# Ordering of the residual-row, norm-parameter and weight loads on the sync queue of the merge and first layer-norm phase

A Trainium2 kernel in raw Bass, reviewed for correctness before it was run.

## The reference

~~~python
import math
import jax, jax.numpy as jnp
from jax import lax
import numpy as np
D_MODEL = 1024
BATCH = 1
SEQ = 1024
DEPTH = 1
DEC_BATCH = 1
DEC_SEQ = 32
PAST_LEN = 256
CHUNK = 64
Q_BLOCK = 128
SB_HEADS = 8
SB_HEAD_DIM = 64
SB_WIDTH = SB_HEADS * SB_HEAD_DIM
MLA_HEADS = 8
MLA_NOPE_DIM = 64
MLA_ROPE_DIM = 32
MLA_V_DIM = 64
MLA_Q_LORA = 384
MLA_KV_LORA = 256
MLA_WIDTH = MLA_HEADS * MLA_V_DIM
ROPE_THETA = 10000.0
PEER_HEADS = 8
PEER_N_KEYS = 128
PEER_N_EXPERTS = PEER_N_KEYS * PEER_N_KEYS
PEER_TOPK = 16
PEER_KEY_DIM = 256
PEER_HALF = PEER_KEY_DIM // 2
PEER_BLOCK = 128
ALPHA = (2.0 * DEPTH) ** 0.25
BETA = (8.0 * DEPTH) ** -0.25
EPS = 1e-5
NEG_INF = -1e30
IN_SIZES = (SB_WIDTH, SB_WIDTH, SB_WIDTH, MLA_Q_LORA, MLA_KV_LORA, MLA_ROPE_DIM, D_MODEL, D_MODEL)
IN_SPLITS = tuple(int(s) for s in np.cumsum(IN_SIZES)[:-1])
IN_WIDTH = int(sum(IN_SIZES))
kernel_name = "hybrid_stickbreak_mla_peer_stream_step"
def layer_norm(x, g, b):
    xf = x.astype(jnp.float32)
    mu = jnp.mean(xf, axis=-1, keepdims=True)
    var = jnp.mean(jnp.square(xf - mu), axis=-1, keepdims=True)
    return ((xf - mu) * lax.rsqrt(var + EPS) * g.astype(jnp.float32) + b.astype(jnp.float32)).astype(x.dtype)
def rms_norm(x, g):
    xf = x.astype(jnp.float32)
    ms = jnp.mean(jnp.square(xf), axis=-1, keepdims=True)
    return (xf * lax.rsqrt(ms + EPS) * g.astype(jnp.float32)).astype(x.dtype)
def rope(x, pos):
    half = x.shape[-1] // 2
    inv = ROPE_THETA ** (-jnp.arange(half, dtype=jnp.float32) / half)
    ang = pos.astype(jnp.float32)[:, None] * inv[None, :]
    shape = (ang.shape[0],) + (1,) * (x.ndim - 3) + (half,)
    cos = jnp.cos(ang).reshape(shape).astype(x.dtype)
    sin = jnp.sin(ang).reshape(shape).astype(x.dtype)
    x1, x2 = x[..., :half], x[..., half:]
    return jnp.concatenate([x1 * cos - x2 * sin, x1 * sin + x2 * cos], axis=-1)
def sweep_queries(attend, q_arrays, q_pos):
    tq = q_pos.shape[0]
    if tq <= Q_BLOCK or tq % Q_BLOCK != 0:
        return attend(*q_arrays, q_pos)
    nb = tq // Q_BLOCK
    def split(a):
        return jnp.swapaxes(a.reshape((a.shape[0], nb, Q_BLOCK) + a.shape[2:]), 0, 1)
    blocks = tuple(split(a) for a in q_arrays) + (q_pos.reshape(nb, Q_BLOCK),)
    out = lax.map(lambda args: attend(*args), blocks)
    out = jnp.swapaxes(out, 0, 1)
    return out.reshape((out.shape[0], tq) + out.shape[3:])
def stick_breaking_attend(q, k, v, q_pos, k_pos):
    z = jnp.einsum('bqhd,bkhd->bhqk', q, k, preferred_element_type=jnp.float32) * (SB_HEAD_DIM ** -0.5)
    causal = k_pos[None, :] < q_pos[:, None]
    log_beta = jax.nn.log_sigmoid(z)
    log_one_minus = jnp.where(causal, jax.nn.log_sigmoid(-z), 0.0)
    suffix = lax.cumsum(log_one_minus, axis=3, reverse=True) - log_one_minus
    a = jnp.where(causal, jnp.exp(log_beta + suffix), 0.0)
    return jnp.einsum('bhqk,bkhd->bqhd', a.astype(v.dtype), v)
def mla_attend(q_nope, q_pe, k_nope, k_pe, v, q_pos, k_pos):
    s = (jnp.einsum('bqhd,bkhd->bhqk', q_nope, k_nope, preferred_element_type=jnp.float32)
         + jnp.einsum('bqhr,bkr->bhqk', q_pe, k_pe, preferred_element_type=jnp.float32))
    s = s * ((MLA_NOPE_DIM + MLA_ROPE_DIM) ** -0.5)
    mask = (k_pos // CHUNK)[None, :] <= (q_pos // CHUNK)[:, None]
    p = jax.nn.softmax(jnp.where(mask, s, NEG_INF), axis=-1)
    return jnp.einsum('bhqk,bkhd->bqhd', p.astype(v.dtype), v)
def peer(h, peer_wq, peer_sub_keys, peer_u, peer_v):
    n = h.shape[0]
    nb = -(-n // PEER_BLOCK)
    hp = jnp.pad(h, ((0, nb * PEER_BLOCK - n), (0, 0))).reshape(nb, PEER_BLOCK, D_MODEL)
    def block(xb):
        q = (xb @ peer_wq).reshape(PEER_BLOCK, PEER_HEADS, 2, PEER_HALF)
        s = jnp.einsum('thcd,hckd->thck', q, peer_sub_keys, preferred_element_type=jnp.float32)
        s1, i1 = lax.top_k(s[:, :, 0], PEER_TOPK)
        s2, i2 = lax.top_k(s[:, :, 1], PEER_TOPK)
        cand_s = (s1[..., :, None] + s2[..., None, :]).reshape(PEER_BLOCK, PEER_HEADS, PEER_TOPK * PEER_TOPK)
        cand_i = (i1[..., :, None] * PEER_N_KEYS + i2[..., None, :]).reshape(PEER_BLOCK, PEER_HEADS, PEER_TOPK * PEER_TOPK)
        top_s, top_pos = lax.top_k(cand_s, PEER_TOPK)
        experts = jnp.take_along_axis(cand_i, top_pos, axis=-1)
        g = jax.nn.softmax(top_s, axis=-1).astype(xb.dtype)
        u = peer_u[experts]
        act = jax.nn.gelu(jnp.einsum('thkd,td->thk', u, xb), approximate=False)
        v = peer_v[experts]
        return jnp.einsum('thk,thkd->td', g * act, v)
    out = lax.map(block, hp).reshape(nb * PEER_BLOCK, D_MODEL)
    return out[:n]
def layer(x, q_pos, past, w_in, q_norm_g, w_uq, kv_norm_g, w_uk, w_uv, w_oa, w_ob, w_out,
          ln1_g, ln1_b, peer_wq, peer_sub_keys, peer_u, peer_v, ln2_g, ln2_b):
    b, t, _ = x.shape
    proj = x @ w_in
    sb_q, sb_k, sb_v, c_q, c_kv, k_r, g_a, g_b = jnp.split(proj, IN_SPLITS, axis=-1)
    sb_q = sb_q.reshape(b, t, SB_HEADS, SB_HEAD_DIM)
    sb_k = sb_k.reshape(b, t, SB_HEADS, SB_HEAD_DIM)
    sb_v = sb_v.reshape(b, t, SB_HEADS, SB_HEAD_DIM)
    q = (rms_norm(c_q, q_norm_g) @ w_uq).reshape(b, t, MLA_HEADS, MLA_NOPE_DIM + MLA_ROPE_DIM)
    q_nope = q[..., :MLA_NOPE_DIM]
    q_pe = rope(q[..., MLA_NOPE_DIM:], q_pos)
    ckv = rms_norm(c_kv, kv_norm_g)
    kpe = rope(k_r, q_pos)
    new_state = (sb_k, sb_v, ckv, kpe)
    if past is None:
        k_sb, v_sb, ckv_all, kpe_all = new_state
        k_pos = q_pos
    else:
        p_k, p_v, p_ckv, p_kpe = past
        k_sb = jnp.concatenate([p_k, sb_k], axis=1)
        v_sb = jnp.concatenate([p_v, sb_v], axis=1)
        ckv_all = jnp.concatenate([p_ckv, ckv], axis=1)
        kpe_all = jnp.concatenate([p_kpe, kpe], axis=1)
        k_pos = jnp.concatenate([jnp.arange(p_k.shape[1], dtype=jnp.int32), q_pos])
    tk = ckv_all.shape[1]
    k_nope = (ckv_all @ w_uk).reshape(b, tk, MLA_HEADS, MLA_NOPE_DIM)
    v_mla = (ckv_all @ w_uv).reshape(b, tk, MLA_HEADS, MLA_V_DIM)
    o_a = sweep_queries(lambda qb, pb: stick_breaking_attend(qb, k_sb, v_sb, pb, k_pos), (sb_q,), q_pos)
    o_b = sweep_queries(lambda qn, qe, pb: mla_attend(qn, qe, k_nope, kpe_all, v_mla, pb, k_pos),
                        (q_nope, q_pe), q_pos)
    merged = (jax.nn.sigmoid(g_a) * (o_a.reshape(b, t, SB_WIDTH) @ w_oa)
              + jax.nn.sigmoid(g_b) * (o_b.reshape(b, t, MLA_WIDTH) @ w_ob))
    h = layer_norm(ALPHA * x + merged @ w_out, ln1_g, ln1_b)
    ff = peer(h.reshape(b * t, D_MODEL), peer_wq, peer_sub_keys, peer_u, peer_v).reshape(b, t, D_MODEL)
    y = layer_norm(ALPHA * h + ff, ln2_g, ln2_b)
    return y, new_state
def setup_inputs(seed: int = 0) -> dict:
    key = jax.random.key(seed)
    ks = jax.random.split(key, 24)
    nrm = jax.random.normal
    f32 = jnp.float32
    w_in = jnp.concatenate([
        nrm(ks[0], (DEPTH, D_MODEL, 2 * SB_WIDTH), f32) * D_MODEL ** -0.5,
        nrm(ks[1], (DEPTH, D_MODEL, SB_WIDTH), f32) * (D_MODEL ** -0.5 * BETA),
        nrm(ks[2], (DEPTH, D_MODEL, IN_WIDTH - 3 * SB_WIDTH), f32) * D_MODEL ** -0.5,
    ], axis=-1)
    return {
        "x_prompt": nrm(ks[3], (BATCH, SEQ, D_MODEL), f32),
        "x_sample": nrm(ks[4], (DEC_BATCH, DEC_SEQ, D_MODEL), f32),
        "cache_sb_k": nrm(ks[5], (DEPTH, DEC_BATCH, PAST_LEN, SB_HEADS, SB_HEAD_DIM), f32),
        "cache_sb_v": nrm(ks[6], (DEPTH, DEC_BATCH, PAST_LEN, SB_HEADS, SB_HEAD_DIM), f32) * BETA,
        "cache_mla_ckv": nrm(ks[7], (DEPTH, DEC_BATCH, PAST_LEN, MLA_KV_LORA), f32),
        "cache_mla_kpe": nrm(ks[8], (DEPTH, DEC_BATCH, PAST_LEN, MLA_ROPE_DIM), f32),
        "w_in": w_in,
        "q_norm_g": 1.0 + 0.01 * nrm(ks[9], (DEPTH, MLA_Q_LORA), f32),
        "w_uq": nrm(ks[10], (DEPTH, MLA_Q_LORA, MLA_HEADS * (MLA_NOPE_DIM + MLA_ROPE_DIM)), f32) * MLA_Q_LORA ** -0.5,
        "kv_norm_g": 1.0 + 0.01 * nrm(ks[11], (DEPTH, MLA_KV_LORA), f32),
        "w_uk": nrm(ks[12], (DEPTH, MLA_KV_LORA, MLA_HEADS * MLA_NOPE_DIM), f32) * MLA_KV_LORA ** -0.5,
        "w_uv": nrm(ks[13], (DEPTH, MLA_KV_LORA, MLA_HEADS * MLA_V_DIM), f32) * (MLA_KV_LORA ** -0.5 * BETA),
        "w_oa": nrm(ks[14], (DEPTH, SB_WIDTH, D_MODEL), f32) * (SB_WIDTH ** -0.5 * BETA),
        "w_ob": nrm(ks[15], (DEPTH, MLA_WIDTH, D_MODEL), f32) * (MLA_WIDTH ** -0.5 * BETA),
        "w_out": nrm(ks[16], (DEPTH, D_MODEL, D_MODEL), f32) * (D_MODEL ** -0.5 * BETA),
        "ln1_g": 1.0 + 0.01 * nrm(ks[17], (DEPTH, D_MODEL), f32),
        "ln1_b": 0.01 * nrm(ks[18], (DEPTH, D_MODEL), f32),
        "peer_wq": nrm(ks[19], (DEPTH, D_MODEL, PEER_HEADS * PEER_KEY_DIM), f32) * D_MODEL ** -0.5,
        "peer_sub_keys": nrm(ks[20], (DEPTH, PEER_HEADS, 2, PEER_N_KEYS, PEER_HALF), f32) * PEER_HALF ** -0.5,
        "peer_u": nrm(ks[21], (DEPTH, PEER_N_EXPERTS, D_MODEL), f32) * D_MODEL ** -0.5,
        "peer_v": nrm(ks[22], (DEPTH, PEER_N_EXPERTS, D_MODEL), f32) * BETA,
        "ln2_g": 1.0 + 0.01 * nrm(ks[23], (DEPTH, D_MODEL), f32),
        "ln2_b": 0.01 * nrm(jax.random.fold_in(ks[23], 1), (DEPTH, D_MODEL), f32),
    }
def reference(x_prompt, x_sample, cache_sb_k, cache_sb_v, cache_mla_ckv, cache_mla_kpe,
              w_in, q_norm_g, w_uq, kv_norm_g, w_uk, w_uv, w_oa, w_ob, w_out, ln1_g, ln1_b,
              peer_wq, peer_sub_keys, peer_u, peer_v, ln2_g, ln2_b):
    past_len = cache_sb_k.shape[2]
    pos_prompt = jnp.arange(x_prompt.shape[1], dtype=jnp.int32)
    pos_sample = past_len + jnp.arange(x_sample.shape[1], dtype=jnp.int32)
    y_p, y_s = x_prompt, x_sample
    states_p, states_s = [], []
    for l in range(DEPTH):
        w = (w_in[l], q_norm_g[l], w_uq[l], kv_norm_g[l], w_uk[l], w_uv[l], w_oa[l], w_ob[l], w_out[l],
             ln1_g[l], ln1_b[l], peer_wq[l], peer_sub_keys[l], peer_u[l], peer_v[l], ln2_g[l], ln2_b[l])
        y_p, st_p = layer(y_p, pos_prompt, None, *w)
        past = (cache_sb_k[l], cache_sb_v[l], cache_mla_ckv[l], cache_mla_kpe[l])
        y_s, st_s = layer(y_s, pos_sample, past, *w)
        states_p.append(st_p)
        states_s.append(st_s)
    sb_k_p = jnp.stack([s[0] for s in states_p])
    sb_v_p = jnp.stack([s[1] for s in states_p])
    ckv_p = jnp.stack([s[2] for s in states_p])
    kpe_p = jnp.stack([s[3] for s in states_p])
    sb_k_s = jnp.stack([s[0] for s in states_s])
    sb_v_s = jnp.stack([s[1] for s in states_s])
    ckv_s = jnp.stack([s[2] for s in states_s])
    kpe_s = jnp.stack([s[3] for s in states_s])
    return (y_p, y_s, sb_k_p, sb_v_p, ckv_p, kpe_p, sb_k_s, sb_v_s, ckv_s, kpe_s)
_drawn_inputs = setup_inputs
def setup_inputs(seed=0):
    import zlib
    import numpy as np
    out = dict(_drawn_inputs(seed))
    spreads = {}
    factors = {'cache_sb_k': 4.814,
     'cache_sb_v': 2.985,
     'cache_mla_kpe': 2.955,
     'q_norm_g': 8.0,
     'kv_norm_g': 5.64,
     'ln2_g': 5.734,
     'ln2_b': 5.545}
    for name, (base, spread) in spreads.items():
        noise = np.random.default_rng([zlib.crc32(name.encode()), seed]).standard_normal(out[name].shape)
        drawn = base * np.exp(spread * noise) if base else spread * noise
        out[name] = __import__('jax').numpy.asarray(drawn.astype(out[name].dtype))
    for name, factor in factors.items():
        out[name] = (out[name] * factor).astype(out[name].dtype)
    return out
~~~

## The kernel before

This version failed with a data race:

~~~text
RaceCondition: Single-core race (core 0)
WRITE(h_stage1_2135) without proper synchronization with prior op READ(w_o4_182) which is PE instruction #646, but this WRITE is only synchronized with PE instructions through #639. The current op is SDMA packets on HWDGE queue of SP (qSPDynamicHW) engines 0,1,2,3,4,5,6,7,8,9,10,11,12,13,14,15 (#94 on engine 0).
Prior Instruction I-2286 :  PE Matmult wait:S[g_gated]>=8 out=[dt.float32@merge_ps0_0_set:[[512, 128], [1, 288]]] in=[dt.float32@sb_outT0_161_set:[[1152, 128], [1, 288]], dt.float32@w_o4_182_set:[[1024, 128], [1, 128]]] start_tensor_calc=True stop_tensor_calc=False tile_size=(128, 128) tile_position=(0, 0) 
Current Instruction I-2185 :  SP DMACopy out=[dt.float32@h_stage1_2135_set:[[1024, 128], [1, 1024]]] in=[dt.float32@in_x_set+131072:[[1024, 128], [1, 1024]]] queue=qSPDynamicHW mode=Copy oob_is_err=True cce_op=AluOpType.bypass single_packet=False ant_dge_precooked=True  update:S[xr_in1]+=16
~~~

Parts that the change does not touch are left out, as marked.

~~~python
from contextlib import ExitStack
import concourse.bass as bass
from concourse import mybir
F32 = mybir.dt.float32
BF16 = mybir.dt.bfloat16
U32 = mybir.dt.uint32
ALU = mybir.AluOpType
ACT = mybir.ActivationFunctionType
AX = mybir.AxisListType.X
P = 128
D = 1024
KC = D // P
SEQ, NEW, PAST = 1024, 32, 256
TOKENS = SEQ + NEW
TILES = SEQ // P
SAMPLE = TILES
HEADS, HD = 8, 64
SBW = HEADS * HD
QL, KVL, RD = 384, 256, 32
QC, VC = QL // P, KVL // P
MD = HD + RD
CHUNK = 64
PKEYS, TOPK, EXPERTS = 128, 16, 128 * 128
ET = EXPERTS // P
ALPHA = 2.0 ** 0.25
EPS = 1e-5
MLA_SCALE = float(MD) ** -0.5
FAR = -1.0e30
LOWEST = -3.0e38
GROUPS = ((0, 1, SAMPLE), (2, 3, 4), (5, 6, 7))
DENSE_TILES = (1, 2, 3)
DENSE = len(DENSE_TILES)
GATHERED = (0, SAMPLE, 4, 5, 6, 7)
EXP_LN = "natural_log_exp_and_others"
FG = 108512
SCORE_STAGES = 6
def rows_of(tile):
    return P if tile < TILES else NEW
class Memory:
    BASE = 16512
# ... lines 41 to 62 left out
def sems(nc, stack, *names, ids=None):
    return [stack.enter_context(nc.semaphore(n, num=None if ids is None else next(ids))) for n in names]
def banks(nc, stack, name, n):
    return [stack.enter_context(nc.psum_tensor(f"{name}{i}", [P, 512], F32)) for i in range(n)]
def hybrid_stream_step(nc, a):
    mem = Memory(nc)
    a["mla_keys"] = nc.dram_tensor("mla_keys", (MD, HEADS, SEQ), F32).ap()
    a["mla_values"] = nc.dram_tensor("mla_values", (SEQ, SBW), F32).ap()
    a["h_rows"] = nc.dram_tensor("h_rows", (TOKENS, D), F32).ap()
    a["peer_scores"] = nc.dram_tensor("peer_scores", ((TILES + 1) * HEADS, P, 2 * PKEYS), F32).ap()
    a["dense_hT"] = nc.dram_tensor("dense_hT", (P, KC, P * DENSE), F32).ap()
    a["sample_sums"] = nc.dram_tensor("sample_sums", (P, D), F32).ap()
# ... lines 75 to 141 left out
class Experts:
    RING, LAG = 9, 4
    NORM_AFTER = 10
    IDS = 192
    SLOTS, FLATS = 22, 8
    STAGE_OPS = (2, 4, 2, 3, 1, 2, 1, 1, 2, 1, 1, 1, 1)
    SOFTMAX_AFTER, INDEX_AFTER = 6, 12
    SHARES = (
# ... lines 150 to 599 left out
def project(nc, mem, a, m, f, g, bg, earlier):
    bg.begin(g.n, "project")
    with ExitStack() as s:
        W = g.width
# ... lines 604 to 606 left out
        NB = 8
# ... lines 608 to 620 left out
        N = len(plan)
# ... lines 622 to 624 left out
        acts = lambda b: sum(1 for n in range(last_of[b] + 1) if on_act[n])
        fixed_in, old_in, filled, copied, turned_by, rope_half, kpe_done, made, zeroed = sems(
            nc, s, "fixed_in", "old_keys_in", "p_filled", "p_copied", "p_turned", "p_rope_half", "kpe_done", "const_made", "zeros_set", ids=bg.ids)
        w_in = sems(nc, s, "w_in_a", "w_in_b", ids=bg.ids)
# ... lines 629 to 641 left out
        def _(sp):
# ... lines 643 to 645 left out
            for b, (col, width, kind) in enumerate(blocks):
                if b >= 2:
                    sp.wait_ge(filled, last_of[b - 2] + 1)
                if b == 0 and g.n > 0:
                    continue
# ... lines 651 to 712 left out
        def _(pe):
            seen = 0
            for n, (b, kind, col, j) in enumerate(plan):
# ... lines 716 to 731 left out
                for k in range(KC):
# ... lines 733 to 739 left out
                    else:
                        mm = nc.tensor.matmul(out[:, 0:W], w[b % 2][:, k, col:col + P], xT[:, k, :],
                                              start=(k == 0), stop=(k == KC - 1))
                mm.then_inc(filled, 1)
        @block.vector
        def _(dve):
            for n, (b, kind, col, j) in enumerate(plan):
                if kind == "r":
                    dve.wait_ge(fixed_in, 32 * len(g.runs))
                    dve.wait_ge(filled, n + 1)
                    nc.vector.tensor_tensor(turned[HD:MD, :], ps[n % NB][HD:MD, 0:W], f["cos"][HD:MD, :], ALU.mult).then_inc(rope_half, 1)
                    nc.vector.tensor_tensor(f["kpeT"][HD:MD, :], ps[n % NB][MD:MD + RD, 0:W], f["sin"][HD:MD, :], ALU.mult).then_inc(turned_by, 1)
# ... lines 752 to 756 left out
        def _(act):
            n = done = 0
            load(act, 1, 1)
            for e, (b, kind, col, j) in enumerate(plan):
                if e and b != plan[e - 1][0] and b + 1 < len(blocks):
                    act.wait_ge(filled, e)
                    load(act, b + 1, 1)
                if kind == "r":
                    bg.act((e + 1) / N)
                    continue
                act.wait_ge(filled, e + 1)
                src = ps[e % NB]
                if kind == "q":
# ... lines 770 to 793 left out
def stick_attend(nc, mem, a, m, f, g, bg, upto):
    bg.begin(g.n, "stick")
    with ExitStack() as s:
# ... lines 797 to 804 left out
        N = len(items)
        E, S, R, A = 4, 6, 8, 4
# ... lines 807 to 811 left out
        Z = 6
# ... lines 813 to 946 left out
def mla_project(nc, mem, a, m, f, g, bg):
    bg.begin(g.n, "mla_project")
    with ExitStack() as s:
# ... lines 950 to 962 left out
        NB = 6
        ps = banks(nc, s, f"mla_ps{g.n}_", NB)
        w_in, g_in, old_in, sq_done, ss_done, root_done, inv_done, normed, filled, copied, roped, turned, kpe_in, out_done = sems(
            nc, s, "uw_in", "gain_in", "old_mla_in", "sq_done", "ss_done", "log_done", "inv_done", "normed",
            "m_filled", "m_copied", "m_roped", "m_turned", "m_kpe", "m_out", ids=bg.ids)
# ... lines 968 to 980 left out
        N = len(plan)
# ... lines 982 to 1023 left out
        def _(pe):
# ... lines 1025 to 1030 left out
            for n, (kind, j, at, width) in enumerate(plan):
# ... lines 1032 to 1048 left out
                else:
                    for k in range(VC):
# ... lines 1051 to 1054 left out
                        else:
                            mm = nc.tensor.matmul(out[0:width, :], latent, w_uv[:, k, :], start=(k == 0), stop=(k == VC - 1))
                mm.then_inc(filled, 1)
        @block.scalar
        def _(act):
# ... lines 1060 to 1070 left out
            for n, (kind, j, at, width) in enumerate(plan):
                if kind != "s":
                    act.wait_ge(filled, n + 1)
                    if kind == "q":
                        nc.scalar.copy(f["mqT"][0:HD, j, :], ps[n % NB][0:HD, 0:W]).then_inc(copied, 1)
# ... lines 1076 to 1084 left out
        def _(dve):
# ... lines 1086 to 1091 left out
            for n, (kind, h, at, width) in enumerate(plan):
                if kind == "q":
                    dve.wait_ge(filled, n + 1)
                    if h:
                        dve.wait_ge(roped, h)
# ... lines 1097 to 1102 left out
def mla_attend(nc, mem, a, m, f, g, bg):
    bg.begin(g.n, "mla")
    with ExitStack() as s:
        items = [(i, h) for i in g.tiles for h in range(HEADS)]
        N = len(items)
# ... lines 1108 to 1120 left out
        sp = [s.enter_context(nc.psum_tensor(f"score_ps{i0 + i}", [P, 1024], F32)) for i in range(2)]
        tp = s.enter_context(nc.psum_tensor(f"probsT_ps{g.n}", [P, 1024], F32))
        op = s.enter_context(nc.psum_tensor(f"mla_out_ps{g.n}", [P, 512], F32))
        oT = s.enter_context(nc.psum_tensor(f"mla_outT_ps{g.n}", [P, 512], F32))
# ... lines 1125 to 1127 left out
        block = s.enter_context(nc.Block(no_gpsimd_drain=True))
        turn = lambda i: g.tiles.index(i)
        @block.sync
        def _(sp):
            for j in range(2):
                for x, w in enumerate((a["w_oa"], a["w_ob"])):
                    sp.dma_start(f["w_o"][j][:, x, :, :], w.rearrange("(k p) c -> p k c", p=P)[:, :, P * j:P * (j + 1)]).then_inc(m["wo0_in"][j], 16)
            for to, at, n in g.runs:
                sp.dma_start(f["gates"][0][:, :, to:to + n], a["gatesT"].rearrange("(g k p) t -> k p g t", g=2, p=P)[0][:, :, at:at + n]).then_inc(m["sig0_in"], 16)
            sp.wait_ge(m["mla_stored"], 32 * min(g.n + 1, len(GROUPS) - 1))
        @block.gpsimd
        def _(pool):
            bg.clear_last(pool)
            if g.n == 0:
                fill_zeros(pool, a, m, 1, 2)
                pool.wait_ge(m["zero_done"], 16 * (EXPERTS * P * DENSE // (P * 4096)))
            bg.pool()
        @block.tensor
        def _(pe):
            for t in range(N + 3):
                if t < N:
                    i, h = items[t]
                    r = rows_of(i)
                    first, nk, _ = keys_of(i)
                    if t >= 2:
                        pe.wait_ge(p_done, t - 1)
                    for c in range(0, nk, 512):
                        w = min(512, nk - c)
                        mm = nc.tensor.matmul(sp[t % 2][0:r, c:c + w], f["mqT"][0:MD, h, g.at[i]:g.at[i] + r],
                                              f["mkT"][0:MD, h, first + c:first + c + w], start=True, stop=True)
                    mm.then_inc(s_done, 1)
                n = t - 1
                if 0 <= n < N:
                    i, h = items[n]
                    r = rows_of(i)
                    pe.wait_ge(p_done, n + 1)
                    if n >= 1:
                        pe.wait_ge(t_copied, n)
                    for x, (off, rows, vt) in enumerate(keys_of(i)[2]):
                        mm = nc.tensor.transpose(tp[0:rows, P * x:P * x + r], p[n % 2][0:r, off:off + rows], m["ident"][0:r, 0:r])
                    mm.then_inc(t_done, 1)
                n = t - 2
                if 0 <= n < N:
                    i, h = items[n]
                    r = rows_of(i)
                    pe.wait_ge(t_copied, n + 1)
                    if h == 0 and turn(i) >= 1:
                        pe.wait_ge(on_done, turn(i))
                    tiles = keys_of(i)[2]
                    for x, (off, rows, vt) in enumerate(tiles):
                        mm = nc.tensor.matmul(op[0:r, HD * h:HD * (h + 1)], pT[n % 2][0:rows, P * x:P * x + r],
                                              f["mv"][0:rows, vt, HD * h:HD * (h + 1)], start=(x == 0), stop=(x == len(tiles) - 1),
                                              skip_group_check=True)
                    mm.then_inc(av_done, 1)
                n = t - 3
                if 0 <= n < N and items[n][1] == HEADS - 1:
                    i = items[n][0]
                    r = rows_of(i)
                    pe.wait_ge(on_done, turn(i) + 1)
                    if turn(i) >= 1:
                        pe.wait_ge(oT_copied, turn(i))
                    for x in range(4):
                        mm = nc.tensor.transpose(oT[:, P * x:P * x + r], on[turn(i) % 2][0:r, P * x:P * (x + 1)], m["ident"][0:r, 0:r])
                    mm.then_inc(oT_done, 1)
        @block.scalar
        def _(act):
            for t in range(N + 1):
                if t < N:
                    i, h = items[t]
                    r = rows_of(i)
                    nk = keys_of(i)[1]
                    act.wait_ge(nm_done, t + 1)
                    if t >= 2:
                        act.wait_ge(t_done, t - 1)
                    bg.exp_ln(act)
                    nc.scalar.activation(p[t % 2][0:r, 0:nk], sp[t % 2][0:r, 0:nk], ACT.Exp, bias=nm[0:r, t:t + 1],
                                         scale=MLA_SCALE, accum_out=rs[0:r, t:t + 1]).then_inc(p_done, 1)
                n = t - 1
                if n >= 0:
                    i, h = items[n]
                    r = rows_of(i)
                    tiles = keys_of(i)[2]
                    act.wait_ge(t_done, n + 1)
                    if n >= 2:
                        act.wait_ge(av_done, n - 1)
                    if i < TILES:
                        nc.scalar.copy(pT[n % 2][:, 0:P * len(tiles)], tp[:, 0:P * len(tiles)]).then_inc(t_copied, 1)
                    else:
                        nc.scalar.copy(pT[n % 2][0:NEW, 0:r], tp[0:NEW, 0:r])
                        for x in (1, 2):
                            ins = nc.scalar.copy(pT[n % 2][:, P * x:P * x + r], tp[:, P * x:P * x + r])
                            if x == 2:
                                ins.then_inc(t_copied, 1)
                bg.act((n + 1) / N)
        @block.vector
        def _(dve):
            cut = 0
            for t in range(N + 3):
                if t < N:
                    i, h = items[t]
                    r = rows_of(i)
                    nk = keys_of(i)[1]
                    dve.wait_ge(s_done, t + 1)
                    if i < TILES:
                        nc.vector.memset(sp[t % 2][0:CHUNK, nk - CHUNK:nk], FAR).then_inc(masked, 1)
                        cut += 1
                        dve.wait_ge(masked, cut)
                    nc.vector.reduce_max(mx[0:r, t:t + 1], sp[t % 2][0:r, 0:nk], AX).then_inc(max_done, 1)
                    dve.wait_ge(max_done, t + 1)
                    nc.vector.tensor_scalar(nm[0:r, t:t + 1], mx[0:r, t:t + 1], -MLA_SCALE, None, ALU.mult).then_inc(nm_done, 1)
                n = t - 2
                if 0 <= n < N and items[n][1] == HEADS - 1:
                    i = items[n][0]
                    r = rows_of(i)
                    dve.wait_ge(av_done, n + 1)
                    dve.wait_ge(p_done, n + 1)
                    at = slice(HEADS * turn(i), HEADS * (turn(i) + 1))
                    nc.vector.reciprocal(ri[0:r, at], rs[0:r, at]).then_inc(inv_done, 1)
                    dve.wait_ge(inv_done, turn(i) + 1)
                    nc.vector.tensor_tensor(on[turn(i) % 2][0:r, :].rearrange("p (h d) -> p h d", h=HEADS),
                                            op[0:r, :].rearrange("p (h d) -> p h d", h=HEADS),
                                            ri[0:r, at].unsqueeze(2).broadcast_to([r, HEADS, HD]), ALU.mult).then_inc(on_done, 1)
                n = t - 3
                if 0 <= n < N and items[n][1] == HEADS - 1:
                    i = items[n][0]
                    r = rows_of(i)
                    dve.wait_ge(oT_done, turn(i) + 1)
                    nc.vector.tensor_copy(f["obT"][:, :, g.at[i]:g.at[i] + r],
                                          oT[:].rearrange("p (x q) -> p x q", x=4)[:, :, 0:r]).then_inc(oT_copied, 1)
                bg.dve(min(1.0, (t + 1) / N))
def h_stores(groups, i):
    return sum((len(tiles) + 1 - i) // 2 for tiles in GROUPS[:groups])
def load_queries(engine, a, halves, h, arrived):
    rows = a["peer_wq"].rearrange("(k p) (h c) -> h p k c", p=P, h=HEADS)[h]
    for c in range(2):
        engine.dma_start(halves[c][:], rows[:, 4 * c:4 * c + 4, :]).then_inc(arrived, 16)
def merge_norm(nc, mem, a, m, f, g, bg):
    bg.begin(g.n, "merge")
    with ExitStack() as s:
        W, T = g.width, len(g.tiles)
        WB, GB = 5, 4
        wo, sig, w_out, gain, b = f["w_o"], f["gates"], f["w_out"], f["ln1_g"], f["ln1_b"]
        runs_before = sum(1 + (0 in tiles) for tiles in GROUPS[:g.n])
        part = [mem.at(f"gated{4 * g.n + i}", FG + 18432 + 1536 * i, [P, W]) for i in range(4)]
        x = [mem.at(f"h_stage{3 * g.n + i}", FG + at, [P, D]) for i, at in enumerate((4096, 8192, 0))]
        st = [mem.at(f"stats{3 * g.n + i}", FG + 99328 + 64 * i, [P, 16]) for i in range(T)]
        mp = banks(nc, s, f"merge_ps{g.n}_", 2)
        ps = banks(nc, s, f"out_ps{g.n}_", 2 * T)
        tp = [mp, ps[0:2], mp]
        filled, opened, gated, merged, out_filled, res_done, step, log_done, rstd_done, centred, h_done, turned, t_copied = sems(
            nc, s, "g_filled", "g_sigmoid", "g_gated", "g_merged", "n_filled", "n_res", "n_step", "n_log", "n_rstd", "n_centred",
            "h_done", "h_turned", "hT_copied", ids=bg.ids)
        sig_in = sems(nc, s, *[f"sig_in{i}" for i in range(GB)], ids=bg.ids)
        wo_in = sems(nc, s, *[f"wo_in{i}" for i in range(WB)], ids=bg.ids)
        out_in = sems(nc, s, *[f"w_out_in{i}" for i in range(KC // 2)], ids=bg.ids)
        x_in = sems(nc, s, *[f"xr_in{i}" for i in range(T)], ids=bg.ids)
        ln_in, = sems(nc, s, "ln1_in", ids=bg.ids)
        dense = [t for t in g.tiles if t in DENSE_TILES]
        after = {0: [], **{j: [(j - 1, n) for n in range(T)] for j in range(1, 5)}, 5: [(4, 0)], 6: [(5, 0), (4, 1)],
                 7: [(6, 0), (5, 1), (7, 0), (6, 1), (7, 1), (4, 2), (5, 2), (6, 2), (7, 2)]}
        share = lambda j: 0.93 * (j + 1) / KC
        block = s.enter_context(nc.Block(no_gpsimd_drain=True))
        @block.sync
        def _(sp):
            def load_w_o(j):
                if j >= WB:
                    sp.wait_ge(filled, j - WB + 1)
                for i, w in enumerate((a["w_oa"], a["w_ob"])):
                    sp.dma_start(wo[j % WB][:, i, :, :], w.rearrange("(k p) c -> p k c", p=P)[:, :, P * j:P * (j + 1)]).then_inc(wo_in[j % WB], 16)
            def load_gates(j):
                if j >= GB:
                    sp.wait_ge(gated, 2 * (j - GB + 1))
                for to, at, n in g.runs:
                    sp.dma_start(sig[j % GB][:, :, to:to + n], a["gatesT"].rearrange("(g k p) t -> k p g t", g=2, p=P)[j][:, :, at:at + n]).then_inc(sig_in[j % GB], 16)
            def load_w_out(k):
                sp.dma_start(w_out[:, k, :], a["w_out"].rearrange("(k p) c -> p k c", p=P)[:, k, :]).then_inc(out_in[k // 2], 16)
            def load_x(n):
                t = g.tiles[n]
                sp.dma_start(x[n][0:rows_of(t), :], a["x"][P * t:P * t + rows_of(t), :]).then_inc(x_in[n], 16)
            load_gates(1)
            load_w_o(2)
            load_gates(2)
            load_w_out(0)
            load_w_o(3)
            load_w_out(1)
            load_gates(3)
            load_w_o(4)
            load_w_out(2)
            for j in range(4, KC):
                load_gates(j)
                if j >= WB:
                    load_w_o(j)
                load_w_out(j - 1)
            load_w_out(KC - 1)
            load_x(0)
            load_x(1)
            sp.dma_start(gain[:], a["ln1_g"].partition_broadcast(P)).then_inc(ln_in, 16)
            sp.dma_start(b[:], a["ln1_b"].partition_broadcast(P)).then_inc(ln_in, 16)
            sp.wait_ge(filled, KC)
            load_x(2)
            sp.wait_ge(gated, 2 * KC)
            for h in range(2):
                load_queries(sp, a, f["wq"][h], h, m["wq_in"][h])
            sp.dma_start(f["sub"][:], a["sub_keysT"].rearrange("(h c p) n -> h p c n", h=HEADS, c=2)[0]).then_inc(m["sub0_in"], 16)
            for n, t in enumerate(g.tiles):
                sp.wait_ge(h_done, n + 1)
                sp.dma_start(a["h_rows"][P * t:P * t + rows_of(t), :], x[n][0:rows_of(t), :]).then_inc(m["h_stored"][n % 2], 16)
                if t in dense:
                    d = P * DENSE_TILES.index(t)
                    sp.wait_ge(t_copied, 2 * (n + 1))
                    sp.dma_start(a["dense_hT"][:, :, d:d + P], f["hT"][:, :, g.at[t]:g.at[t] + P]).then_inc(m["hT_stored"], 16)
        @block.gpsimd
        def _(pool):
            bg.clear_last(pool)
            bg.pool()
        @block.tensor
        def _(pe):
            for j in range(KC):
                if j < 2:
                    pe.wait_ge(m["wo0_in"][j], 32 * (g.n + 1))
                else:
                    pe.wait_ge(wo_in[j % WB], 32 * (j // WB + (j % WB >= 2)))
                if j >= 1:
                    pe.wait_ge(gated, 2 * j)
                for i, o in enumerate((f["oaT"], f["obT"])):
                    for k in range(4):
                        mm = nc.tensor.matmul(mp[i][:, 0:W], wo[j % WB][:, i, k, :], o[:, k, :], start=(k == 0), stop=(k == 3))
                mm.then_inc(filled, 1)
                for k, n in after[j]:
                    r, at = rows_of(g.tiles[n]), g.at[g.tiles[n]]
                    pe.wait_ge(merged, k + 1)
                    pe.wait_ge(out_in[k // 2], 32)
                    for c in range(2):
                        mm = nc.tensor.matmul(ps[2 * n + c][0:r, :], f["mergedT"][:, k, at:at + r], w_out[:, k, 512 * c:512 * (c + 1)],
                                              start=(k == 0), stop=(k == KC - 1))
                        if k == KC - 1:
                            mm.then_inc(out_filled, 1)
            for n in range(T):
                r = rows_of(g.tiles[n])
                pe.wait_ge(h_done, n + 1)
                if n >= 2:
                    pe.wait_ge(t_copied, 2 * (n - 1))
                for k in range(KC):
                    mm = nc.tensor.transpose(tp[n][k // 4][:, P * (k % 4):P * (k % 4) + r], x[n][0:r, P * k:P * (k + 1)], m["ident"][0:r, 0:r])
                    if k % 4 == 3:
                        mm.then_inc(turned, 1)
        @block.scalar
        def _(act):
            for j in range(KC):
                if j == 0:
                    act.wait_ge(m["sig0_in"], 16 * (runs_before + len(g.runs)))
                else:
                    act.wait_ge(sig_in[j % GB], 16 * len(g.runs) * (j // GB + (j % GB > 0)))
                bg.table = ACT.Sigmoid
                nc.scalar.activation(sig[j % GB][:], sig[j % GB][:], ACT.Sigmoid).then_inc(opened, 1)
                if j >= 2:
                    bg.act(share(j - 1))
            bg.act(share(KC - 1))
            bg.act(share(KC - 1))
            for n in range(T + 1):
                if n < T:
                    r = rows_of(g.tiles[n])
                    act.wait_ge(step, 3 * n + 3)
                    bg.exp_ln(act)
                    nc.scalar.activation(st[n][0:r, 14:15], st[n][0:r, 13:14], ACT.Ln, bias=m["eps"][0:r, :]).then_inc(log_done, 1)
                    act.wait_ge(log_done, n + 1)
                    nc.scalar.activation(st[n][0:r, 15:16], st[n][0:r, 14:15], ACT.Exp, scale=-0.5).then_inc(rstd_done, 1)
                k = n - 1
                if k >= 0:
                    t = g.tiles[k]
                    r, at = rows_of(t), g.at[t]
                    for y in range(2):
                        act.wait_ge(turned, 2 * k + y + 1)
                        src = tp[k][y][:].rearrange("p (x q) -> p x q", x=4)[:, :, 0:r]
                        nc.scalar.copy(f["hT"][:, 4 * y:4 * y + 4, at:at + r], src).then_inc(t_copied, 1)
            bg.act(1)
        @block.vector
        def _(dve):
            for j in range(KC):
                dve.wait_ge(opened, j + 1)
                dve.wait_ge(filled, j + 1)
                if j >= 2:
                    dve.wait_ge(merged, j - 1)
                for i in range(2):
                    nc.vector.tensor_tensor(part[2 * (j % 2) + i][:], mp[i][:, 0:W], sig[j % GB][:, i, :], ALU.mult).then_inc(gated, 1)
                dve.wait_ge(gated, 2 * (j + 1))
                nc.vector.tensor_tensor(f["mergedT"][:, j, :], part[2 * (j % 2)][:], part[2 * (j % 2) + 1][:], ALU.add).then_inc(merged, 1)
                bg.dve(share(j))
            dve.wait_ge(ln_in, 32)
            for n, t in enumerate(g.tiles):
                r = rows_of(t)
                row, s_ = x[n][0:r, :], st[n]
                dve.wait_ge(x_in[n], 16)
                for c in range(2):
                    cols = slice(512 * c, 512 * (c + 1))
                    dve.wait_ge(out_filled, 2 * n + c + 1)
                    nc.vector.scalar_tensor_tensor(x[n][0:r, cols], x[n][0:r, cols], ALPHA, ps[2 * n + c][0:r, :],
                                                   ALU.mult, ALU.add).then_inc(res_done, 1)
                for c in range(2):
                    dve.wait_ge(res_done, 2 * n + c + 1)
                    nc.vector.bn_stats(s_[0:r, 6 * c:6 * c + 6], x[n][0:r, 512 * c:512 * (c + 1)]).then_inc(step, 1)
                dve.wait_ge(step, 3 * n + 2)
                nc.vector.bn_aggr(s_[0:r, 12:14], s_[0:r, 0:12]).then_inc(step, 1)
                dve.wait_ge(step, 3 * n + 3)
                nc.vector.scalar_tensor_tensor(row, row, s_[0:r, 12:13], gain[0:r, :], ALU.subtract, ALU.mult).then_inc(centred, 1)
                dve.wait_ge(centred, n + 1)
                dve.wait_ge(rstd_done, n + 1)
                nc.vector.scalar_tensor_tensor(row, row, s_[0:r, 15:16], b[0:r, :], ALU.mult, ALU.add).then_inc(h_done, 1)
            bg.dve(1)
def score_experts(nc, mem, a, m, f, g, bg, following):
    bg.begin(g.n, "scores")
    with ExitStack() as s:
        W, T = g.width, len(g.tiles)
        i0 = 2 * g.n
        wide = P * T
        wq = f["wq"]
        qT = [mem.at(f"peer_qT{i0 + i}", FG + 18432 + 3072 * i, [P, 2, wide]) for i in range(2)]
        SB = SCORE_STAGES
        stage = [mem.at(f"score_stage{SB * g.n + i}", FG + 24576 + 1024 * i, [P, 2 * PKEYS]) for i in range(SB)]
        qp = banks(nc, s, f"peer_q_ps{g.n}_", 4)
        scp = banks(nc, s, f"peer_score_ps{g.n}_", 4)
        q_filled, q_copied, scored, kept = sems(nc, s, "q_filled", "q_copied", "scored", "scores_kept", ids=bg.ids)
        wq_in = sems(nc, s, "wq_in_a", "wq_in_b", "wq_in_c", "wq_in_d", ids=bg.ids)
        sub_in, = sems(nc, s, "sub_keys_in", ids=bg.ids)
        sc_out, stored = m["scores_stored"], HEADS * sum(len(tiles) for tiles in GROUPS[:g.n]) // SB
        per = 3 if g.sample else 2
        copies = 2 + 2 * g.sample
        block = s.enter_context(nc.Block(no_gpsimd_drain=True))
        units = HEADS * T
        @block.sync
        def _(sp):
            for i in range(2):
                sp.wait_ge(m["h_stored"][i], 16 * h_stores(g.n + 1, i))
            load_queries(sp, a, wq[2], 2, wq_in[2])
            sp.dma_start(f["subs"][:], a["sub_keysT"].rearrange("(h c p) n -> p h c n", h=HEADS, c=2)[:, 1:HEADS]).then_inc(sub_in, 16)
            load_queries(sp, a, wq[3], 3, wq_in[3])
            for g2, f2 in following:
                for to, at, n in g2.runs:
                    sp.dma_start(f2["xT"][:, :, to:to + n], a["xT"].rearrange("(k p) t -> p k t", p=P)[:, :, at:at + n]).then_inc(m["x_in"], 16)
                sp.dma_start(f2["w_in"][0][:], a["w_in"].rearrange("(k p) c -> p k c", p=P)[:, :, 0:SBW]).then_inc(m["w0_in"], 16)
            if not following:
                sp.dma_start(m["dense_hT_in"][:], a["dense_hT"]).then_inc(m["hTd_in"], 16)
                for e in range(2):
                    sp.dma_start(m["key_columns"][e][:], a["key_columns"][e]).then_inc(m["keys_in"][e], 16)
            for h in range(4, HEADS):
                sp.wait_ge(q_filled, 2 * (h - 3))
                load_queries(sp, a, wq[h % 4], h, wq_in[h % 4])
            sp.wait_ge(m["hT_stored"], 16 * sum(t in DENSE_TILES for tiles in GROUPS[:g.n + 1] for t in tiles))
        @block.gpsimd
        def _(pool):
            bg.clear_last(pool)
            bg.pool()
        @block.tensor
        def _(pe):
            for h in range(HEADS + 1):
                if h < HEADS:
                    if h < 2:
                        pe.wait_ge(m["wq_in"][h], 32 * (g.n + 1))
                    else:
                        pe.wait_ge(wq_in[h % 4], 32 * (h // 4 + (h % 4 >= 2)))
                    for c in range(2):
                        if h >= 2:
                            pe.wait_ge(q_copied, copies * (h - 2) + copies * (c + 1) // 2)
                        for k in range(KC):
                            mm = nc.tensor.matmul(qp[2 * (h % 2) + c][:, 0:W], wq[h % 4][k // 4][:, k % 4, PKEYS * c:PKEYS * (c + 1)], f["hT"][:, k, :],
                                                  start=(k == 0), stop=(k == KC - 1))
                        mm.then_inc(q_filled, 1)
                if h >= 1:
                    pe.wait_ge(q_copied, copies * h)
                    if h == 1:
                        pe.wait_ge(m["sub0_in"], 16 * (g.n + 1))
                    elif h == 2:
                        pe.wait_ge(sub_in, 16)
                    for x, t in enumerate(g.tiles):
                        n = T * (h - 1) + x
                        if n >= 4:
                            pe.wait_ge(kept, n - 3)
                        for c in range(2):
                            mm = nc.tensor.matmul(scp[n % 4][:, PKEYS * c:PKEYS * (c + 1)], qT[(h - 1) % 2][:, c, P * x:P * (x + 1)],
                                                  f["sub"][:, c, :] if h == 1 else f["subs"][:, h - 2, c, :], start=True, stop=True)
                        mm.then_inc(scored, 1)
        @block.scalar
        def _(act):
            for h in range(HEADS + 1):
                if h < HEADS:
                    for c in range(2):
                        act.wait_ge(q_filled, 2 * h + c + 1)
                        if h >= 2:
                            act.wait_ge(scored, T * (h - 1))
                        src = qp[2 * (h % 2) + c]
                        real = P * len(g.prompt)
                        nc.scalar.copy(qT[h % 2][:, c, 0:real], src[:, 0:real]).then_inc(q_copied, 1)
                        if g.sample:
                            nc.scalar.copy(qT[h % 2][:, c, real:wide].rearrange("p (q n) -> p q n", q=4),
# ... lines 1522 to 1536 left out
def dense_experts(nc, mem, a, m, bg):
    bg.begin(len(GROUPS), "dense")
    with ExitStack() as s:
        W = P * DENSE
        LAG, AHEAD = 24, 2
        KB, VB, GB, AB = 5, 5, 4, LAG + 5
# ... lines 1543 to 1550 left out
        out = [s.enter_context(nc.psum_tensor(f"dense_out_ps{i}", [P, D], F32)) for i in range(DENSE)]
        (filled, gelud, gated, v_filled, summed, res, step, log_done, rstd_done, bias_done, scaled, gained, y_done, y_out) = sems(
            nc, s, "dense_filled", "dense_gelu", "dense_weighed", "dense_out_filled", "sample_summed", "l_res", "l_step", "l_log",
            "l_rstd", "l_bias", "l_scaled", "l_gained", "l_done", "l_out", ids=bg.ids)
# ... lines 1555 to 1561 left out
        def _(sp):
            table = a["experts"].rearrange("(n p) c -> n p c", p=P)
            gates_of = a["gates_by_expert"].rearrange("(n p t) o -> n p (t o)", p=P, t=W)
            for it in range(ET + LAG):
                if 2 <= it < ET:
                    if it >= KB:
                        sp.wait_ge(filled, it - KB + 1)
                    sp.dma_start(keys[it % KB][:], a["key_columns"][it]).then_inc(keys_in[it % KB], 16)
                e = it - LAG + 4
# ... lines 1571 to 1581 left out
                if it == ET:
                    sp.wait_ge(filled, ET)
                    sp.dma_start(ln_g[:], a["ln2_g"].partition_broadcast(P)).then_inc(ln_in, 16)
                    sp.dma_start(ln_b[:], a["ln2_b"].partition_broadcast(P)).then_inc(ln_in, 16)
# ... lines 1586 to 1603 left out
        def _(pe):
            pe.wait_ge(m["hTd_in"], 16)
            for it in range(ET + LAG):
                if it < ET:
# ... lines 1608 to 1610 left out
                    for k in range(KC):
                        mm = nc.tensor.matmul(up[it % 2][:, 0:W], keys[it % KB][:, k, :], hTd[:, k, :], start=(k == 0), stop=(k == KC - 1))
                    mm.then_inc(filled, 1)
                e = it - LAG
                if e >= 0:
# ... lines 1616 to 1634 left out
        def _(act):
            wait_for_scores(act, m, len(GROUPS))
            for it in range(ET + LAG):
                if it < ET:
                    act.wait_ge(filled, it + 1)
                    if it >= AB:
                        act.wait_ge(v_filled, it - AB + 1)
# ... lines 1642 to 1696 left out
def kernel(x_prompt, x_sample, cache_sb_k, cache_sb_v, cache_mla_ckv, cache_mla_kpe, w_in, q_norm_g, w_uq, kv_norm_g,
# ... lines 1698 to 1740 left out
    a = {k: nc.dram_tensor(f"in_{k}", v.shape, F32, kind="ExternalInput").ap() for k, v in arrays.items()}
    a["gates_by_expert"] = nc.dram_tensor("gates_by_expert", (EXPERTS * P * DENSE, 1), F32).ap()
    a["dense_acts"] = nc.dram_tensor("dense_acts", (EXPERTS, P * DENSE), F32).ap()
    a["gatesT"] = nc.dram_tensor("gatesT", (2 * D, TOKENS), F32).ap()
    outs = {"out_y": (TOKENS, D), "out_kT": (SBW, TOKENS), "out_v": (TOKENS, SBW), "out_ckvT": (KVL, TOKENS), "out_kpeT": (RD, TOKENS)}
    for k, shape in outs.items():
        a[k] = nc.dram_tensor(k, shape, F32, kind="ExternalOutput").ap()
# ... lines 1748 to 1757 left out
~~~

## The change

The merge phase keeps five output-weight stages and reuses their bytes for the residual rows `x[n]` that feed the first layer norm. The change holds the load of the second residual tile until the PE has finished the fifth merge column, `sp.wait_ge(filled, 5)`, so the stage it lands on is no longer being read. The layer-norm gain and bias loads move ahead of that wait, so they still go out early. The third tile keeps its later wait on `filled` reaching `KC`.

~~~diff
--- before.py
+++ after.py
@@ -1319,11 +1319,12 @@
                     load_w_o(j)
                 load_w_out(j - 1)
             load_w_out(KC - 1)
             load_x(0)
-            load_x(1)
             sp.dma_start(gain[:], a["ln1_g"].partition_broadcast(P)).then_inc(ln_in, 16)
             sp.dma_start(b[:], a["ln1_b"].partition_broadcast(P)).then_inc(ln_in, 16)
+            sp.wait_ge(filled, 5)
+            load_x(1)
             sp.wait_ge(filled, KC)
             load_x(2)
             sp.wait_ge(gated, 2 * KC)
             for h in range(2):
~~~

## The check

The check is the build for the chip, then a run in the instruction-level simulator with its race detector on. The run must end, and the outputs must be finite and agree with the reference within bounds. The ways it can end:

A. it passes
B. a data race: two accesses to the same memory (SBUF, PSUM or DRAM) that nothing orders, a PSUM bank conflict among them
C. a semaphore race: a wait that different increments can meet, or an increment or clear that is not ordered with a wait and can change what the wait sees
D. deadlock or hang: instructions wait on each other for ever, whether the build finds the cycle, the simulator stops, or the run times out
E. NaN or inf turns up in an output or on the way
F. wrong values: finite, but they differ from the reference by more than the check allows
G. a read of memory that was never written or still holds another tile's data, or an access out of bounds
H. the build refuses the kernel: no space, an operand or instruction that the hardware rules do not allow, or a check of the builder such as low-precision accumulation
I. the chip stops the program with an error

## The review, before the run

**The reported conflict.** `x[1]` is `h_stage1` at `FG + 8192`, 4096 bytes per partition, and it shares bytes with `w_o4`. With `WB = 5`, `wo[j % WB]` maps j = 0..7 to stages 0, 1, 2, 3, 4, 0, 1, 2. Stage 4 is therefore read only in trip j = 4, by eight matmuls. `mm.then_inc(filled, 1)` sits on the last of them, so `filled >= 5` covers them all.

The numbers in the report agree. Before the change, the strongest earlier wait on SP was `sp.wait_ge(gated, 2 * (j - GB + 1))` at j = 7, which is `gated >= 8`. That implies `filled >= 4` through the vector engine, and this is PE #639. The `after[3]` products are 3 tiles times 2 halves, #640 to #645, and #646 is the first matmul of j = 4. The new wait reaches #653.

**Write after write on the same bytes.** The `load_w_o(4)` DMA completes before PE passes `wo_in[4] >= 32`, which precedes `filled = 5`. It is ordered before `load_x(1)`.

**`load_x(0)`, still without its own wait.** If stages 2, 3 and 4 lie at `FG + 0`, `4096` and `8192`, as the offset order `(4096, 8192, 0)` suggests, `x[0]` lies on stage 3. That stage is read only at j = 3, which `gated >= 8` covers. The failing run also went past this DMA without a complaint. `x[2]` would lie on stage 2, whose last read is j = 7, and `sp.wait_ge(filled, KC)` covers that.

**Deadlock.** Before the new wait, SP has issued all gate loads, all `w_o` loads and all eight `w_out` rows. PE trip 4 needs `wo_in[4]`, `gated >= 8`, and products up to k = 3. None needs `x` or the norm parameters. The vector engine first waits for `ln_in` and `x_in` after its eight merge trips, so no cycle appears.

**Semaphore counts.**
- `wo_in`: j = 2..6 wait 32, and j = 7 waits 64 on stage 2, whose second load is issued after `filled >= 3`. Safe.
- `sig_in`: one set of run increments for j = 1..4, two for j = 5..7. Safe.
- `out_in[k // 2]`: two loads, wait 32. Safe.
- `ln_in`: two loads, `dve.wait_ge(ln_in, 32)`. The move does not change the count.
- `x_in[n]`: one semaphore per tile, wait 16. Safe.
- `filled`: incremented only by PE, and 5 then 8 on SP is monotonic.

**Gain and bias.** They now precede `load_x(1)` on the queue, but that load carried no wait before, so they are ordered behind exactly the same waits as earlier. Their addresses are not shown, and the failing run stopped before showing whether they are clean.

**PSUM.** `mp` and `ps` take 2 + 6 = 8 banks. Each (k, n) pair in `after` appears once and in rising k. `out_filled` rises in tile order 0, 1, 2, as the vector engine expects. Transposes reuse `mp` after `h_done` and, for n = 2, after `t_copied >= 2`. They reuse `ps[0:2]` only after `h_done >= 2`. Safe.

**Later users.** `load_queries` for heads 0 and 1 waits for `gated >= 16`, by which point gates and `w_o` reads are over. `h_stored` expects 2 and 1 stores per group, matching n % 2. `wq_in` in the scoring phase counts 32, 32, 64 correctly.

**Numerics.** Values and arithmetic order are unchanged; only a load is later.

**Least trust.** The address map of `f["w_o"]`, `f["gates"]`, `f["ln1_g"]` and `f["wq"]` is left out. If `h_stage1` also touched a buffer read after j = 4, or if the norm rows or the early `wq` halves aliased something live, a second race would surface past the point where the earlier run stopped. The offset order and the reported instruction numbers argue against this for `h_stage1`.

Chances: A 74%, B 16%, C 2%, D 2%, E 1%, F 3%, G 1%, H 1%, I 0%.

Forecast: A

## The result

The version passed the check. It also gave the right result on a Trainium2 chip.

## Why

**The one place that raced.** The earlier report names a write of `h_stage1` against a read of `w_o4`, so `x[1]` shares bytes with the fifth weight stage. PE reads `wo[j % WB]` with `WB = 5`, so over j = 0..7 only trip j = 4 reads stage 4. That trip has two loops of four matmuls, and `mm.then_inc(filled, 1)` is on the last of the eight. The Trainium skill's TensorE page states that matmuls complete in program order, so `filled >= 5` means all eight are finished. The new `sp.wait_ge(filled, 5)` stands directly before `load_x(1)`.

**Why the old order fell one trip short.** Before the change, the strongest wait above `load_x(1)` was in `load_gates(7)`: `sp.wait_ge(gated, 2 * (j - GB + 1))`, which is `gated >= 8`. The vector engine reaches 8 only after `dve.wait_ge(filled, j + 1)` at j = 3, which is `filled >= 4`. `load_w_o(7)` adds only `filled >= 3`.

The report agrees. Its prior read waits on `g_gated` for 8, which is `pe.wait_ge(gated, 2 * j)` at j = 4, and its bound is #639. Between that bound and #646, `after[3]` places three tiles times two halves, which is six matmuls.

**What the two runs decide.** Two things differ: the gain and bias loads come earlier, and the wait is new. Moving the loads adds no wait, so the new wait is what orders the pair. The reordering without the wait was not run.

**The slip that would have broken it.** `filled >= 4` looks just as deliberate, but it adds nothing to what `gated >= 8` already implied, so the same pair would stay unordered. In the other direction, placing the wait above `load_w_o(4)` would stall. In code order, SP would wait for `filled` 5 before issuing that load, and PE would wait for `wo_in[4]` before the matmuls that raise it. Neither variant was run.

**No cycle where it stands.** When SP reaches the wait, it has issued all gate, `w_o` and `w_out` loads. PE's route to `filled = 5` needs `wo0_in`, `wo_in`, `gated`, `merged` and `out_in`. In the printed code none of them depends on `x`, `gain` or `b`; the background work in `bg` is left out, and for it the passing run is the evidence. The vector engine takes `dve.wait_ge(ln_in, 32)` only after its eight merge trips.

**Write after write.** The stage-4 weight load must land before `x[1]` is written. PE takes `wo_in[4] >= 32` before trip j = 4, so `filled >= 5` carries that order to SP.

**The neighbours.** `load_x(0)` keeps only the inherited `filled >= 4`, which is enough if `x[0]` lies on stage 3, read only at j = 3. `load_x(2)` keeps `sp.wait_ge(filled, KC)`, enough for any stage. `ln_in` still gets two loads of 16 against a wait of 32, and `x_in` has one semaphore per tile.

**Not settled.** The addresses of `f["w_o"]`, `f["ln1_g"]` and `f["ln1_b"]` are left out. That `x[0]` and `x[2]` share bytes with stages 3 and 2 is inferred from the offsets `(4096, 8192, 0)`. The pass shows that the detector found no conflict in the layout under these waits, but not what the layout is. No run shows what the wait costs in time.

## On a chip

The version also gave the right result on a Trainium2 chip, so for this kernel the question is answered for the timing of that run. A right result alone would not prove the order, because an unordered pair can land in the lucky order; the order rests on the `filled` wait in the code, and the simulator's race detector found nothing unordered. Queue position would not have replaced that wait: it orders nothing against PE's reads, and the Trainium skill's DMA page says that even loads on one queue may finish writing out of order.

## The review in hindsight

The forecast was right. The deciding step was counting which trip reads the shared stage and what SP already knew: "Stage 4 is therefore read only in trip j = 4", set against "`gated >= 8`. That implies `filled >= 4`". This showed both why the old version raced and why 5 is the smallest value that helps. Checking it against #639 and #646 of the report made the reading firm.

The deadlock check also mattered, since a new wait on the issuing queue can starve the engine it waits for. The review listed what PE trip 4 needs and found the loads behind it issued above the wait.

The placement of `x[0]` and `x[2]` was marked as an "if" and stays an inference. The 16% left on B matched the real gap: the earlier run stopped at the race it reported and could not vouch for later accesses. One detail was looser than needed: `filled = 5` needs the products up to k = 2, because the k = 3 products of `after[4]` come after that increment. It does not change the conclusion, and no other step of the review turned out wrong.

## What to carry to other kernels

When a load reuses bytes of a ring stage, find the last trip that reads that stage and require the reader's count to pass it. Check also that the increment sits on the last reading instruction or on a later one that proves it complete, that the reads of any other engine are ordered before the load too, and that the stage's own load has landed by then. Then work out what the waits already in front of the load imply, because a new wait that only repeats them fixes nothing. After adding a wait to a queue that feeds other engines, list what the awaited engine still needs, directly or through other engines, and check that every such load on that queue is issued above the wait.
